# A change to a kernel

A Trainium2 kernel in raw Bass. Each change is traced through the code before it is run; then its result is given, and at the end why.

## The inputs

From the reference program:

~~~python
D_MODEL = 1024
BATCH = 1
SEQ = 256
DEPTH = 2
D_MIX = D_MODEL
HEAD_DIM = 64
A_HEADS = 6
A_DIM = A_HEADS * HEAD_DIM
IDX_HEADS = 4
IDX_DIM = 64
TOPK_MAX = 256
Q_BLOCK = 128
B_HEADS = 6
B_DK = 64
B_DV = 64
B_DIM = B_HEADS * B_DV
HGRN_CHUNK = 64
C_GROUPS = 4
C_DIM = D_MIX - A_DIM - B_DIM
C_GROUP_DIM = C_DIM // C_GROUPS
C_CHUNK = 128
ROPE_THETA = 10000.0
F_DENSE = 2816
N_EXPERTS = 8
TOP_K = 2
F_EXPERT = 3584
N_DENSE = (DEPTH + 1) // 2
N_MOE = DEPTH // 2
EPS = 1e-6
IN_WIDTHS = (A_DIM, HEAD_DIM, HEAD_DIM, IDX_HEADS * IDX_DIM, IDX_DIM, IDX_HEADS, B_HEADS * B_DK, B_HEADS * B_DK, B_HEADS * B_DV, B_HEADS * B_DV, 2 * C_DIM)
IN_DIM = sum(IN_WIDTHS)
NSA_HEADS = 6
NSA_KV_GROUPS = 2
NSA_REP = NSA_HEADS // NSA_KV_GROUPS
N_BRANCH = 3
CMP_LEN = 32
CMP_STRIDE = 16
CMP_HIDDEN = 2 * HEAD_DIM
SEL_BLOCK = 64
SEL_TOP_N = 16
WINDOW = 512
NSA_Q_BLOCK = 32
MLA_HEADS = 5
MLA_Q_RANK = 256
MLA_KV_RANK = 128
MLA_NOPE_DIM = 64
MLA_ROPE_DIM = 32
MLA_V_DIM = 64
def setup_inputs(seed=0):
    out = dict(first_inputs(seed))
    for name, value in second_inputs(seed + 1).items():
        if name != "x":
            out[name + "_2"] = value
    return out
def setup_inputs(seed=0):
    import zlib
    import numpy as np
    out = dict(_drawn_inputs(seed))
    spreads = {}
    factors = {'hgrn_out_norm': 5.238,
     'gmlp_vnorm_g': 7.005,
     'gmlp_vnorm_b': 5.12,
     'gmlp_b_s': 7.888,
     'ln1_gain_2': 2.981,
     'cmp_pos_k_2': 8.0,
     'cmp_pos_v_2': 11.847,
     'mla_q_norm_2': 8.0,
     'mla_kv_norm_2': 8.0,
     'ret_gn_gain_2': 6.437,
     'ln2_gain_2': 4.414}
    for name, (base, spread) in spreads.items():
        noise = np.random.default_rng([zlib.crc32(name.encode()), seed]).standard_normal(out[name].shape)
        drawn = base * np.exp(spread * noise) if base else spread * noise
        out[name] = __import__('jax').numpy.asarray(drawn.astype(out[name].dtype))
    for name, factor in factors.items():
        out[name] = (out[name] * factor).astype(out[name].dtype)
    return out
~~~

## The kernel

This version passes the check below. Parts that the changes do not touch are left out, as marked.

~~~python
from contextlib import ExitStack
import numpy as np
import concourse.bass as bass
from concourse import mybir
F32 = mybir.dt.float32
I32 = mybir.dt.int32
ALU = mybir.AluOpType
ACT = mybir.ActivationFunctionType
AX = mybir.AxisListType.X
P = 128
S = 256
D = 1024
KD = D // P
DEPTH = 2
# ... lines 15 to 19 left out
F_DENSE, F_EXPERT, D_FF, NE = 2816, 3584, 4096, 8
SLOTS, SLOT = 7, 4096
# ... lines 22 to 25 left out
def constants():
    parts = []
# ... lines 28 to 30 left out
    def add(name, a):
        a = np.asarray(a, np.float32)
        a = a.reshape(a.shape[0], -1)
        if a.shape[0] < P:
            a = np.concatenate([a, np.zeros((P - a.shape[0], a.shape[1]), np.float32)])
        CONST[name] = (sum(x.shape[1] for x in parts), a.shape[1])
        parts.append(a)
# ... lines 38 to 54 left out
    def rates(theta, dim, heads, at, width=P):
# ... lines 56 to 87 left out
def vector_rows():
    at = [0, 0, 0]
    for tile, name, rows in ((0, "c", 8), (0, "g_norm_mix", 16), (0, "g_norm_ffn", 16), (0, "g_final", 8),
# ... lines 91 to 94 left out
        VEC_LOADS.append((name, tile, at[tile], rows))
# ... lines 96 to 100 left out
vector_rows()
IN1 = [(0, 512), (512, 836), (836, 1220), (1220, 1604), (1604, 1988), (1988, 2372), (2372, 2884)]
IN2 = [(0, 512), (512, 1024), (1024, 1426), (1426, 1906), (1906, 2226), (2226, 2546), (2546, 2866)]
IN1_ORDER = (4, 3, 2, 1, 6, 0, 5)
# ... lines 105 to 112 stand in the diff
def expert_items(kind, g):
    return [(kind, g, b) for b in range(EXPERT_GROUPS[g][1] // 512)]
def stream_items():
    before = [("ada", 0, i) for i in range(4)]
    experts, after = [], []
    for layer in range(DEPTH):
        out = before
        for i in IN1_ORDER:
            if i == 5:
                out += [("ada", 0, 4), ("ada", 0, 5)] * (layer == 0) + [("gmlp", layer)]
            out.append(("in1", layer, i))
        if layer == 0:
# ... lines 125 to 137 stand in the diff
        experts += expert_items("egate", g) + expert_items("eup", g)
        if g:
            experts += expert_items("edown", g - 1)
    experts += expert_items("edown", n - 1)
    for layer in range(DEPTH):
# ... lines 143 to 145 left out
        for kind in ("sup", "sdown"):
            for i in range(n):
                after += [(kind, layer, i), (kind + "room", layer, i)]
    assert len(experts) % SLOTS == 0
    return before, experts, after
BEFORE, EXPERTS, AFTER = stream_items()
FIRST_EXPERT = len(BEFORE)
FIRST_AFTER = FIRST_EXPERT + NE * len(EXPERTS)
PLACE = {item: n for n, item in enumerate(BEFORE)}
# ... lines 155 to 158 left out
        self.known, self.names, self.last = known, {}, {}
    def up(self, engine, *name):
        self.last[engine] = self.last.get(engine, 0) + 1
        if name:
            assert (engine, *name) not in self.names, name
            self.names[(engine, *name)] = self.last[engine]
        return 1
    def at(self, engine, *name):
        if self.known is None:
            return 1
        return self.known[(engine, *name)]
    def now(self, engine):
        return self.last[engine]
def program(nc, given, out, known, stop=None, dumps=None):
    count = Counts(known)
    up, at, now = count.up, count.at, count.now
    with ExitStack() as ctx:
        def sb(name, shape, dt=F32):
            return ctx.enter_context(nc.sbuf_tensor(name, shape, dt))
        def sem(name):
            return ctx.enter_context(nc.semaphore(name))
# ... lines 180 to 183 left out
        xT = sb("xT", [P, KD, S])
        hT = sb("hT", [P, KD, S])
        mixT = sb("mixT", [P, KD, S])
        cond = sb("cond", [P, KD])
        mods = sb("mods", [P, DEPTH, 48])
# ... lines 189 to 193 left out
        acc = ctx.enter_context(nc.psum_tensor("acc", [P, 4, 512], F32))
        wrk = ctx.enter_context(nc.psum_tensor("wrk", [P, 4, 512], F32))
# ... lines 196 to 212 left out
            return vec[:, t, r + i:r + i + n]
        params_landed = sem("params_landed")
        landed = [sem(f"landed{i}") for i in range(SLOTS)]
        freed_by_pe = sem("freed_by_pe")
# ... lines 217 to 223 stand in the diff
        picked = sem("picked")
        pick_turned = sem("pick_turned")
        pick_ready = sem("pick_ready")
        gathered = sem("gathered")
        tokens_ready = sem("tokens_ready")
        rows_ready = sem("rows_ready")
        scattered = sem("scattered")
        share_added = sem("share_added")
# ... lines 232 to 237 stand in the diff
        first_picked = sem("first_picked")
# ... lines 239 to 245 stand in the diff
            kind = item[0]
# ... lines 247 to 255 stand in the diff
        for n, item in enumerate(BEFORE):
            note(n, item)
        before_experts = dict(counts)
        for i, item in enumerate(EXPERTS):
            note(FIRST_EXPERT + i, item)
        assert counts["pe"] - before_experts["pe"] == FREED
        counts["pe"] += FREED * (NE - 1)
        for i in range(SLOTS):
            s_, v_, d_ = free[FIRST_EXPERT + len(EXPERTS) - SLOTS + i]
            free[FIRST_AFTER - SLOTS + i] = (s_, v_ + d_ * (NE - 1), 0)
        for i, item in enumerate(AFTER):
            note(FIRST_AFTER + i, item)
        def free_of(n):
            return free[n][0], free[n][1]
        def freeing(item):
            assert free[PLACE[item]][0] is freed_by_pe
            return free[PLACE[item]][1]
        def slot_of(item):
            return ring[:, PLACE[item] % SLOTS, :]
        def w_cols(item, width):
            return slot_of(item)[:, 0:KD * width].rearrange("p (k f) -> p k f", k=KD)
        def by_rows(w):
            return w.rearrange("(k p) f -> p k f", p=P)
        g = given
        def loads(item):
# ... lines 281 to 284 left out
            if item[0] == "in2" and item[2] == 0:
                w = by_rows(g["w_in_2"][item[1]])
                v = w_cols(item, 512)
# ... lines 288 to 290 left out
            if kind in ("in1", "in2"):
                a, b = (IN1 if kind == "in1" else IN2)[item[2]]
                w = g["w_in" if kind == "in1" else "w_in_2"][item[1]]
                return [(w_cols(item, b - a), by_rows(w)[:, :, a:b])]
# ... lines 295 to 309 stand in the diff
                return [(v[:, :, h, :], w[:, :, h * (D_FF // 2) + S * item[2]:h * (D_FF // 2) + S * item[2] + S]) for h in range(2)]
            if kind == "sdown":
                v = s.rearrange("p (h t d) -> p h t d", h=2, t=2)
# ... lines 313 to 342 left out
        for n, item in enumerate(BEFORE):
# ... lines 344 to 348 left out
        for i, item in enumerate(AFTER):
# ... lines 350 to 352 left out
        def landing(item):
            n = PLACE[item]
            return landed[n % SLOTS], land[n]
# ... lines 356 to 364 left out
        x_landed, c_landed, rest_landed = sem("x_landed"), sem("c_landed"), sem("rest_landed")
# ... lines 366 to 379 left out
        def body_sync(sp):
# ... lines 381 to 383 left out
            for n, item in enumerate(BEFORE):
# ... lines 385 to 391 left out
                if n >= SLOTS:
                    sp.wait_ge(*free_of(n - SLOTS))
                for place, src in loads(item):
                    sp.dma_start(place, src).then_inc(landed[n % SLOTS], 16)
            if stop is None:
                sources = {"egate": g["moe_w_gate"], "eup": g["moe_w_up"], "edown": g["moe_w_down"]}
                def expert_load(item, n, which):
# ... lines 399 to 401 left out
                    if kind == "edown":
                        f += 512 * b
                        rows = 2 if w == 1024 else 1
                        sp.dma_start(ring[:, n % SLOTS, :].rearrange("p (b x) -> p b x", b=4 // rows),
                                     src[f:f + 512].rearrange("(b p j) d -> p b (j d)", p=P, j=rows)).then_inc(landed[n % SLOTS], 16)
# ... lines 407 to 430 left out
        accv = acc[:, :, :].rearrange("p b (h t) -> p (b h) t", t=S)
# ... lines 432 to 434 left out
        def settle(eng, name, s):
            eng.wait_ge(s, now(name))
# ... lines 437 to 561 left out
        def ada_dve(dve, l, i):
            item = ("ada", l, i)
            w = w_cols(item, 512)
            dve.wait_ge(*landing(item))
            n = 12 * l + i
            if n >= ADA_BY_PE + 2 and n not in LATE_ADA:
                dve.wait_ge(pe_done, at("pe", "ada", n - 2 - len(LATE_ADA) if n - 2 in LATE_ADA else n - 2))
            dst = ada_part(n)
            for k in range(KD):
                if k == 0:
                    ins = dve.tensor_scalar(dst, w[:, k, :], cond[:, k:k + 1], None, ALU.mult)
                else:
                    settle(dve, "dve", dve_done)
                    ins = dve.scalar_tensor_tensor(dst, w[:, k, :], cond[:, k:k + 1], dst, ALU.mult, ALU.add)
                if k < KD - 1:
                    ins.then_inc(dve_done, up("dve"))
                else:
                    ins.then_inc(freed_by_dve, 1)
        def ada_bank(n):
            return wrk[:, 2, 0:48] if n in LATE_ADA else wrk[:, 3, 64 * (n // 12):64 * (n // 12) + 48]
        def ada_pe(pe, l, i):
            n = 12 * l + i
            pe.wait_ge(freed_by_dve, n + 1 - ADA_BY_PE)
            for j in range(4):
                mm = pe.matmul(ada_bank(n)[:, 4 * i + j:4 * i + j + 1], ada_part(n)[:, j * P:(j + 1) * P], ones[:, 0:1],
                               start=True, stop=True)
            mm.then_inc(pe_done, up("pe", "ada", n))
# ... lines 589 to 593 left out
        def ada_end_dve(dve, l, first, last):
            dve.wait_ge(pe_done, at("pe", "ada", 12 * l + last))
            a, b = 4 * first, 4 * last + 4
            dve.tensor_tensor(mods[:, l, a:b], ada_bank(12 * l + last)[:, a:b], columns("b_ada", 48 * l + a, b - a), ALU.add)\
               .then_inc(dve_done, up("dve", "mods", l, last))
            settle(dve, "dve", dve_done)
            if l and first != 4:
                gain_dve(dve, l, 0 if first == 0 else 1)
# ... lines 602 to 624 left out
        def keep_busy_pe(pe, n, bank=acc):
# ... lines 626 to 792 left out
        Z = lambda o, *shape: carve(SCR, o, *shape)
# ... lines 794 to 847 left out
        def att_pe(pe, tag, branches, beside=lambda u: None, late=()):
# ... lines 849 to 860 left out
        def att_dve(dve, tag, branches, beside=lambda u: None):
# ... lines 862 to 909 left out
        def att_act(act, tag, branches, beside=lambda u: None):
# ... lines 911 to 1137 left out
        def kv_pe(pe, l, a):
# ... lines 1139 to 1145 left out
            for t in range(2):
                for turn in range(2):
                    for h in range(2):
                        r = HD * ((h + turn) % 2)
                        mm = pe.matmul(acc[HD * h:HD * h + HD, 2 + r // HD, S * t:S * t + S], r_kT[r:r + HD, 2 * a + t, HD * h:HD * h + HD],
                                       r_pick[4 * a + 2 * h + t][r:r + HD].rearrange("p b v -> p (b v)"), start=True, stop=True,
                                       skip_group_check=True)
# ... lines 1153 to 1257 left out
        def picks_pool(pool, l, a):
            if a == 0:
                pool.wait_ge(dve_done, at("dve", "index", l, 3))
# ... lines 1261 to 1263 left out
            else:
                pool.wait_ge(dve_done, at("dve", "band end", l) if l else at("dve", "mods", 0, 9))
# ... lines 1266 to 1283 left out
        def head_norm_dve(dve, l):
# ... lines 1285 to 1287 left out
            dve.wait_ge(pe_done, at("pe", "o sums", l))
# ... lines 1289 to 1293 left out
            for lo, hi in ((0, 2), (2, 3)):
                n = (hi - lo) * S
                dve.tensor_tensor(mixT[:, 3 + lo:3 + hi, :], r_o[:, lo:hi, :], wrk[:, 1 + lo // 2, 0:n].rearrange("p (a t) -> p a t", t=S), ALU.mult)\
                   .then_inc(dve_done, up("dve", "b out", l) if lo else up("dve"))
        F_ACT = Z(0, 8, S)
        F_SIL = Z(2048, 4, S)
        def tile_base(kind, l):
            return {"dense": 0, "moe": F_DENSE // P, "mlp": F_DENSE // P + NE * UP_TILES + l * (D_FF // P)}[kind]
# ... lines 1302 to 1388 stand in the diff
            return lambda k: mods[:, l, o + k:o + k + 1]
        def gain_col(i):
            return lambda k: gain[:, i, k:k + 1]
        def residual_of(tag):
            return lambda k: (dve_done, at("dve", "residual", tag, k))
        def x_ready(l):
            return residual_of(("ffn", 0)) if l else (lambda k: (act_done, at("act", "x")))
# ... lines 1396 to 1453 left out
        def step1_act(act, l, step):
            n = number1(l, step)
            kind, _, name = step.partition(" ")
            if kind == "p":
                plan, i = plan1_place(l, name)
                if name == "bg0":
                    act.wait_ge(dve_done, at("dve", "index", l, 3))
# ... lines 1461 to 1475 left out
        def block1_pe(pe, l):
# ... lines 1477 to 1502 left out
            def beside(u):
                if u < 3:
                    kv_pe(pe, l, u)
                else:
                    inter_pe(pe, l, u - 3)
            att_pe(pe, tag, branches1(l), beside)
            items = out_items("out1", l)
# ... lines 1510 to 1522 left out
        def block1_act(act, l):
# ... lines 1524 to 1546 left out
            def beside(u):
                if u < 3:
                    kv_act(act, l, u)
# ... lines 1550 to 1590 left out
            def beside(u):
                if 2 <= u < 5:
                    states_dve(dve, l, u - 2)
                elif u == 5:
                    head_sum_dve(dve, l)
# ... lines 1596 to 1646 left out
        MOE = tile_base("moe", 0)
# ... lines 1648 to 1693 left out
                dve.tensor_tensor(m_cmp[2 + t], m_cmp[2 + t], K("before").rearrange("p (a b) -> p a b", a=NE), ALU.mult)\
# ... lines 1695 to 1746 left out
            dve.tensor_tensor(o_same, o_same, K("before").rearrange("p (a b) -> p a b", a=NE), ALU.mult).then_inc(ordered, 1)
# ... lines 1748 to 2368 left out
        STEPS_FIRST = ("p nq0", "p nq1", "p nq2", "p nkc", "p nvc", "p nks", "r nkc", "p nvs0", "p nvs1", "r nks", "p nkw",
                       "r nq0", "p nvw0", "r nq1", "p nvw1", "r nkw", "p ng0", "r nq2", "p ng1", "p cq0", "p cq1")
        BESIDE = (("p ckv", "p kpe"), ("p rq0", "sums"), ("p rq1", "r kpe"), ("p rq2", "r rq0"), ("p rk0", "r rq1"),
# ... lines 2372 to 2432 left out
        def steps_beside(u):
            first = len(STEPS_FIRST) + sum(len(steps) for steps in BESIDE[:u])
            return range(first, first + len(BESIDE[u])) if u < len(BESIDE) else ()
        def branches2(l):
            out = []
            for i, br, g_ in [(i, br, g_) for i in range(3) for br in range(3) for g_ in range(2)]:
# ... lines 2439 to 2447 left out
                out.append(dict(q=q, k=k, v=v, mask=K("cmp_hide") if br == 0 else K("causal"), kind="cmp" if br == 0 else "causal",
                                scale=float(HD) ** -0.5, gate=lambda t, c=3 * h + br: n_gate[:, t, c:c + 1], first=br == 0,
                                last=br == 2, head=2 * i + g_, p0=HD * (h % 2), place=mixT[HD * (h % 2):HD * (h % 2) + HD, h // 2, :],
# ... lines 2451 to 2462 left out
        UPPER = slice(HD, P)
# ... lines 2464 to 2466 left out
        def ret_pe(pe, l):
# ... lines 2468 to 2506 left out
            items = out_items("out2", l)
# ... lines 2508 to 2525 left out
        def ret_dve(dve, l):
            decay = slot_of(("decay", l))[:, 0:5 * 384].rearrange("p (h n) -> p h n", h=5)
            dve.wait_ge(*landing(("decay", l)))
            for h in range(5):
# ... lines 2530 to 2532 left out
                ins = dve.tensor_tensor(t_a[h % 4], wrk[:, h % 4, 0:384], decay[:, h, :], ALU.mult)
                if h < 4:
                    ins.then_inc(dve_done, up("dve", "decayed", l, h))
                else:
                    ins.then_inc(freed_by_dve, 1)
            parts = ((UPPER, slice(0, 1), wrk[UPPER, 2:3, 0:S]),
# ... lines 2539 to 2560 left out
        def late_norm_act(act, tag, x_ready, gain_of):
            for k in range(KD):
                act.wait_ge(*x_ready(k))
                act.activation(late_squares[:, k, :], xT[:, k, :], ACT.Square).then_inc(act_done, up("act", "squares", tag, k))
                act.activation(hT[:, k, :], xT[:, k, :], ACT.Identity, scale=gain_of(k), bias=0.0).then_inc(act_done, up("act", "h", tag, k))
            root_act(act, at("dve", "mean square", tag), ("root", tag), late_rstd)
        def late_norm_pe(pe, tag):
# ... lines 2568 to 2570 left out
            mm.then_inc(pe_done, up("pe", "sum of squares", tag))
        def late_norm_dve(dve, tag):
            dve.wait_ge(pe_done, at("pe", "sum of squares", tag))
            dve.tensor_scalar(late_rstd, wrk[:, 3, 0:S], 1.0 / D, EPS, ALU.mult, ALU.add).then_inc(dve_done, up("dve", "mean square", tag))
            inverse_root_dve(dve, ("root", tag), late_rstd)
            settle(dve, "dve", dve_done)
        N_UP = D_FF // 512
        ALL_ACTS = Z(0, 32, S)
        A4 = ALL_ACTS.rearrange("p (h a) s -> p h a s", h=2)
        z_sums = Z(8448, 2, 4, S)
        z_flat = Z(8448, 2, 1024)
# ... lines 2582 to 2591 stand in the diff
            kind, l, i = mlp_item(l, n)
            return kind + "room", l, i
        def up_blocks(l, i):
            v = slot_of(("sup", l, i)).rearrange("p (k h c) -> p k h c", k=KD, h=2)
            return {(a, b): v[:, 4 * a:4 * a + 4, b, :] for a in range(2) for b in range(2)}
        def down_blocks(l, i):
            v = slot_of(("sdown", l, i)).rearrange("p (h t b m x) -> p h t b m x", h=2, t=2, b=2, m=4)
            return {(a, b): v[:, a, :, b] for a in range(2) for b in range(2)}
        def weight_sum(l, n, i):
            v = slot_of(mlp_room(l, n))[:, (i - 1) * 1024:i * 1024]
# ... lines 2602 to 2612 left out
        def rise_fast_pe(pe, l, i):
            item = ("sup", l, i)
            raw = up_blocks(l, i)
            ts = {n: weight_sum(l, i, n) for n in (1, 2, 3, 4)}
            stationary = {1: raw[0, 0], 2: raw[1, 0], 3: raw[1, 1], 4: ts[4], 5: ts[1], 6: ts[2], 7: ts[3]}
            moving = {1: hT[:, 0:4, 0:P], 2: hT[:, 4:8, 0:P], 3: token_sums[:, 3], 4: hT[:, 4:8, P:S],
                      5: token_sums[:, 0], 6: token_sums[:, 1], 7: token_sums[:, 2]}
            pe.wait_ge(*landing(item))
            for o, x in enumerate(UP_ORDER):
                if i:
                    pe.wait_ge(combined, combined_at(l, i - 1) + LAST_READ[x])
# ... lines 2624 to 2639 left out
            mm.then_inc(freed_by_pe, 2)
        def fall_fast_pe(pe, l, i):
            raw = down_blocks(l, i)
            n = N_UP + i
            ts = {j: weight_sum(l, n, j) for j in (1, 2, 3, 4)}
            sums = act_sums(i)
            stationary = {1: raw[0, 0], 2: raw[1, 0], 3: raw[1, 1], 4: ts[4], 5: ts[1], 6: ts[2], 7: ts[3]}
            low, high = (A4[:, h, 2 * i:2 * i + 2, :] for h in range(2))
            moving = {1: low[:, :, 0:P], 2: high[:, :, 0:P], 3: sums[:, 3], 4: high[:, :, P:S], 5: sums[:, 0], 6: sums[:, 1], 7: sums[:, 2]}
            last = i == N_UP - 1
            pe.wait_ge(*landing(("sdown", l, i)))
            pe.wait_ge(squared, N_UP * l + i + 1)
            for x in LAST_ORDER if last else UP_ORDER:
# ... lines 2653 to 2662 left out
                if i == 0:
                    pe.wait_ge(combined, combined_at(l, N_UP - 1) + LAST_READ[x])
# ... lines 2665 to 2668 left out
                if last and x != LAST_ORDER[-1]:
                    mm.then_inc(fallen, 1)
            mm.then_inc(freed_by_pe, 2)
# ... lines 2672 to 2690 left out
        def weight_sums_dve(dve, l, n):
            room = mlp_room(l, n)
            raw = up_blocks(l, n) if n < N_UP else down_blocks(l, n - N_UP)
            t1, t2, t3, t4 = (weight_sum(l, n, i) for i in (1, 2, 3, 4))
            dve.wait_ge(*landing(mlp_item(l, n)))
            dve.wait_ge(*free_of(PLACE[room] - SLOTS))
            if n < N_UP:
                parts = [(lambda v: v)]
            else:
                parts = [(lambda v: v[:, 0]), (lambda v: v[:, 1])]
            for out_, a, b, wait in ((t1, raw[0, 1], raw[0, 0], 0), (t3, raw[1, 1], raw[0, 1], 0), (t2, raw[1, 1], t1, 1), (t4, raw[1, 0], t2, 3)):
                if wait:
                    dve.wait_ge(weights_summed, weights_at(l, n, wait))
                for part in parts:
                    ins = dve.tensor_tensor(part(out_), part(a), part(b), ALU.subtract)
                ins.then_inc(weights_summed, 1)
        def token_sums_dve(dve, l):
            s1, s2, s3, s4 = (token_sums[:, i] for i in range(4))
# ... lines 2709 to 2716 left out
        def act_sums_dve(dve, l, i):
            s1, s2, s3, s4 = (act_sums(i)[:, j] for j in range(4))
            low, high = (A4[:, h, 2 * i:2 * i + 2, :] for h in range(2))
# ... lines 2720 to 2722 left out
            base = 4 * (N_UP * l + i)
# ... lines 2724 to 2729 left out
        def combine_dve(dve, l, i):
            def two(v):
                return v.rearrange("p (t x) -> p t x", t=2)
            def z_(h, tok):
                return z_sums[:, i % 2].rearrange("p (h t) s -> p h t s", h=2)[:, h, :, tok * P:(tok + 1) * P]
            p2, p5, p6, p7, p3, p4 = (two(up_region(x)) for x in UP_ORDER[1:])
            own = combined_at(l, i)
            first = two(kept[:, i % 2, :])
            v2, v3, v4 = two(u2), two(u3), two(u4)
# ... lines 2739 to 2759 left out
            def four(v):
                return v.rearrange("p (m x) -> p m x", m=4)
# ... lines 2762 to 2765 left out
            def add(out_, a, b):
                dve.tensor_tensor(out_, a, b, ALU.add).then_inc(dve_done, up("dve"))
# ... lines 2768 to 2806 left out
        def block2_pe(pe, l):
# ... lines 2808 to 2819 left out
            def beside(u):
                for n in steps_beside(u):
                    step_pe(pe, l, n)
# ... lines 2823 to 2829 left out
        def block2_act(act, l):
# ... lines 2831 to 2844 left out
            def beside(u):
                for n in steps_beside(u):
                    step_act(act, l, n)
                if u == LATENTS_AT:
                    latent_squares_act(act, l)
                if u == LATENTS_AT + 2:
                    root_act(act, at("dve", "latent mean squares", l), ("latent root", l), l_tmp[:, 0:512])
                if u == SHARED_KEY_AT:
                    shared_key_act(act, l)
# ... lines 2854 to 2857 left out
        def block2_dve(dve, l):
# ... lines 2859 to 2869 left out
            def beside(u):
                if u == LATENTS_AT + 3:
                    latents_dve(dve, l)
                for n in steps_beside(u):
                    step_dve(dve, l, n)
# ... lines 2875 to 2884 left out
        def end_act(act):
            x_ready = residual_of(("mlp", 1))
            for k in range(KD):
                act.wait_ge(*x_ready(k))
                act.activation(end_squares[:, k, :], xT[:, k, :], ACT.Square).then_inc(act_done, up("act"))
# ... lines 2890 to 2898 left out
        def end_pe(pe):
# ... lines 2900 to 2903 left out
            mm.then_inc(pe_done, up("pe", "end sums"))
# ... lines 2905 to 2908 left out
        def end_dve(dve):
            dve.wait_ge(pe_done, at("pe", "end sums"))
# ... lines 2911 to 2920 left out
        def _(sp):
            body_sync(sp)
            for t in range(2):
# ... lines 2924 to 2927 left out
                sp.dma_start(out[0, rows, 512:D], y_tok[:, t, 512:D]).then_inc(out_landed, 16)
            sp.wait_ge(out_landed, 64)
        @block.gpsimd
        def _(pool):
            start_pool(pool)
            for l in range(DEPTH):
                picks_pool(pool, l, 0)
# ... lines 2935 to 2940 stand in the diff
            block1_act(act, 0)
            dense_act(act)
            block1_act(act, 1)
# ... lines 2944 to 2993 left out
~~~

## The check

Each version is built for the chip and then run in the instruction-level simulator with its race detector on. The run must end, and the outputs must be finite and agree with the reference within bounds. A version can fail by a data race, a semaphore race, a deadlock, NaN or inf, wrong values, a read of memory that it has not written, or a refusal by the build. The simulator fills memory that was never written with NaN and refuses most reads of bytes that still belong to an earlier tile.

## Change 1, to the kernel above

~~~diff
--- before.py
+++ after.py
@@ -105,8 +105,12 @@
 ADA_BY_PE = 10
 DENSE_ADA = [(0, 10), (0, 11)] + [(1, i) for i in range(12)]
 LATE_SUMS = range(6, 10)
-def dense_ada(g):
-    return range(3 * g, min(3 * g + 3, len(DENSE_ADA)))
+D_UNITS = (F_DENSE // 256 + 1) // 2
+DENSE_ADA_AT = (0, 1, 3, 4, 6, 7, 9, 10, 11, 12, 13, 14, 15, 16)
+def d_pairs(u):
+    return min(2, F_DENSE // 256 - 2 * u)
+def dense_step(n):
+    return (("sgate", "srise")[n % 2], n // 2) if n < 2 * D_UNITS else ("sfall", n - 2 * D_UNITS)
 def ffn_groups(width):
     return [(f, min(512, width - f)) for f in range(0, width, 512)]
 EXPERT_GROUPS = [(f, min(1024, F_EXPERT - f)) for f in range(0, F_EXPERT, 1024)]
@@ -125,13 +129,10 @@
             out += [("ada", 0, 6), ("ada", 0, 7), ("ada", 0, 8), ("ada", 0, 9)]
         out += [("out1", layer, h) for h in range(2)]
         if layer == 0:
-            groups = ffn_groups(F_DENSE)
-            for g in range(len(groups)):
-                out += [("gate", g), ("up", g)]
-                out += [("ada", *DENSE_ADA[n]) for n in dense_ada(g)]
-                if g:
-                    out.append(("down", g - 1))
-            out.append(("down", len(groups) - 1))
+            for n in range(3 * D_UNITS):
+                kind, u = dense_step(n)
+                out += [(kind, u), (kind + "room", u)]
+                out += [("ada", *DENSE_ADA[i]) for i, step in enumerate(DENSE_ADA_AT) if step == n - 1]
     before.append(("router",))
     n = len(EXPERT_GROUPS)
     for g in range(n):
@@ -217,7 +218,6 @@
         freed_by_dve = sem("freed_by_dve")
         pe_done, act_done = sem("pe_done"), sem("act_done")
         dve_done, pool_done = sem("dve_done"), sem("pool_done")
-        ffn_up = sem("ffn_up")
         ffn_silu = sem("ffn_silu")
         ffn_act = sem("ffn_act")
         ffn_read = sem("ffn_read")
@@ -232,6 +232,9 @@
         ordered = sem("ordered")
         light_turned, light_ready = sem("light_turned"), sem("light_ready")
         general_up = sem("general_up")
+        d_first_sums, d_weight_sums, d_token_sums = sem("d_first_sums"), sem("d_weight_sums"), sem("d_token_sums")
+        d_act_sums_done, d_produced, d_first_kept = sem("d_act_sums_done"), sem("d_produced"), sem("d_first_kept")
+        d_combined, d_fallen = sem("d_combined"), sem("d_fallen")
         weights_summed, tokens_summed, acts_summed = sem("weights_summed"), sem("tokens_summed"), sem("acts_summed")
         produced, first_kept, combined = sem("produced"), sem("first_kept"), sem("combined")
         z_ready, squared, fallen = sem("z_ready"), sem("squared"), sem("fallen")
@@ -239,7 +242,7 @@
         quarters_picked = sem("quarters_picked")
         last_rows, last_weights, last_share = sem("last_rows"), sem("last_weights"), sem("last_share")
         out_landed = sem("out_landed")
-        free, counts = {}, {"pe": 0, "dve": 0, "up": 0}
+        free, counts = {}, {"pe": 0, "dve": 0}
         UP_TILES = F_EXPERT // P
         FREED = len(EXPERTS)
         def note(n, item):
@@ -247,9 +250,6 @@
             if kind == "decay" or (kind == "ada" and item[1:] >= (0, ADA_BY_PE)):
                 counts["dve"] += 1
                 free[n] = (freed_by_dve, counts["dve"], 0)
-            elif kind == "up":
-                counts["up"] += ffn_groups(F_DENSE)[item[-1]][1] // P
-                free[n] = (ffn_up, counts["up"], 0)
             else:
                 counts["pe"] += 1
                 free[n] = (freed_by_pe, counts["pe"], FREED)
@@ -295,15 +295,19 @@
             if kind in ("out1", "out2"):
                 w = g["w_out" if kind == "out1" else "w_out_2"][item[1]]
                 return [(w_cols(item, 512), by_rows(w)[:, :, item[2] * 512:item[2] * 512 + 512])]
-            if kind in ("gate", "up"):
-                f, n = ffn_groups(F_DENSE)[item[1]]
-                return [(w_cols(item, n), by_rows(g["ffn_w_" + kind][0])[:, :, f:f + n])]
-            if kind == "down":
-                f, n = ffn_groups(F_DENSE)[item[1]]
-                return [(s[:, 0:n * KD].rearrange("p (j d) -> p j d", d=D),
-                         g["ffn_w_down"][0, f:f + n].rearrange("(j p) d -> p j d", p=P))]
-            if kind in ("suproom", "sdownroom"):
+            if kind.endswith("room"):
                 return []
+            if kind in ("sgate", "srise"):
+                n, first = P * d_pairs(item[1]), S * item[1]
+                v = s[:, 0:2 * KD * n].rearrange("p (k h c) -> p k h c", k=KD, h=2)
+                w = by_rows(g["ffn_w_gate" if kind == "sgate" else "ffn_w_up"][0])
+                return [(v[:, :, h, :], w[:, :, h * (F_DENSE // 2) + first:h * (F_DENSE // 2) + first + n]) for h in range(2)]
+            if kind == "sfall":
+                t, first = d_pairs(item[1]), S * item[1]
+                v = s[:, 0:2 * t * D].rearrange("p (h t d) -> p h t d", h=2, t=t)
+                w = g["ffn_w_down"][0]
+                return [(v[:, h], w[h * (F_DENSE // 2) + first:h * (F_DENSE // 2) + first + P * t].rearrange("(t p) d -> p t d", p=P))
+                        for h in range(2)]
             if kind == "sup":
                 v = s.rearrange("p (k h c) -> p k h c", k=KD, h=2)
                 w = by_rows(g["w_up_2"][item[1]])
@@ -1302,87 +1306,258 @@
         def group_base(kind, l):
             n_d, n_e, n_m = (len(ffn_groups(w)) for w in (F_DENSE, F_EXPERT, D_FF))
             return {"dense": 0, "moe": n_d, "mlp": n_d + NE * n_e + l * n_m}[kind]
-        def dense_items(g):
-            return ("gate", g), ("up", g), ("down", g)
-        def ffn_up_pe(pe, g, width, items, base, gbase, beside=lambda j: None):
-            f, n = ffn_groups(width)[g]
-            gate, up_ = items
-            for j in range(n // P):
-                i = base + 4 * g + j
-                if i >= 3:
-                    pe.wait_ge(ffn_act, i - 2)
-                for item, lo in ((gate, 0), (up_, S)):
-                    if item is None:
-                        continue
-                    if j == 0:
-                        pe.wait_ge(*landing(item))
-                    w = w_cols(item, n)
-                    for k in range(KD):
-                        if i == 0 and lo == 0:
-                            pe.wait_ge(act_done, at("act", "h", ("ffn", 0), k))
-                        mm = pe.matmul(wrk[:, i % 3, lo:lo + S], w[:, k, j * P:(j + 1) * P], hT[:, k, :],
-                                       start=(k == 0), stop=(k == KD - 1))
-                    if item is gate and j == n // P - 1:
-                        mm.then_inc(freed_by_pe, 1)
-                mm.then_inc(ffn_up, 1)
-                beside(j)
-        def ffn_down_pe(pe, g, width, item, base, gbase, tag):
-            groups = ffn_groups(width)
-            f, n = groups[g]
-            w = slot_of(item)[:, 0:n * KD].rearrange("p (j d) -> p j d", d=D)
-            pe.wait_ge(*landing(item))
-            pe.wait_ge(ffn_act, base + 4 * g + n // P)
-            for m in range(KD):
-                for j in range(n // P):
-                    mm = pe.matmul(accv[:, m, :], w[:, j, m * P:(m + 1) * P], F_ACT[:, 4 * (g % 2) + j, :],
-                                   start=(g == 0 and j == 0 and m % 2 == 0), stop=(g == len(groups) - 1 and j == n // P - 1),
-                                   skip_group_check=True)
-                if g == len(groups) - 1 and m in (1, 3, 5):
-                    mm.then_inc(pe_done, up("pe", "down", tag, m))
-            mm.then_inc(freed_by_pe, 1)
-        def down_wait(tag, item, m):
-            return (freed_by_pe, freeing(item)) if m >= 6 else (pe_done, at("pe", "down", tag, m | 1))
+        D_RISES, D_FALLS = 2 * D_UNITS, D_UNITS
+        DENSE_ACTS = Z(6144, 2, F_DENSE // (2 * P), S)
+        d_zs = [Z(0, 1024), Z(1024, 1024)]
+        d_silu = Z(2048, 1024)
+        d_kept = [Z(3072, S), Z(11776, S)]
+        d_u2, d_u3, d_u4 = (Z(3328 + S * i, S) for i in range(3))
+        d_w2, d_w3, d_w4, d_first = (Z(2048 + 512 * i, 512) for i in range(4))
+        PRODUCT = {1: wrk[:, 0, :], 2: wrk[:, 1, :], 5: wrk[:, 2, :], 6: acc[:, 0, :], 7: acc[:, 1, :], 3: acc[:, 2, :], 4: acc[:, 3, :]}
+        UP_ORDER, LAST_ORDER = (1, 2, 5, 6, 7, 3, 4), (1, 6, 5, 7, 2, 4, 3)
+        LAST_READ = {1: 1, 2: 1, 5: 5, 6: 2, 7: 4, 3: 6, 4: 7}
+        token_sums = mixT[:, :, :].rearrange("p k t -> p (k t)").rearrange("p (s k t) -> p s k t", s=4, k=4)
+        def d_item(n):
+            return dense_step(n)
+        def d_room(n):
+            kind, u = d_item(n)
+            return kind + "room", u
+        def d_unit(n):
+            return n // 2 if n < D_RISES else n - D_RISES
+        def d_blocks(n):
+            u = d_unit(n)
+            t = d_pairs(u)
+            if n < D_RISES:
+                v = slot_of(d_item(n))[:, 0:KD * 2 * t * P].rearrange("p (k h c) -> p k h c", k=KD, h=2)
+                return {(a, b): v[:, 4 * a:4 * a + 4, b, :] for a in range(2) for b in range(2)}
+            v = slot_of(d_item(n))[:, 0:2 * t * D].rearrange("p (h t b m x) -> p h t b m x", h=2, t=t, b=2, m=4)
+            return {(a, b): v[:, a, :, b] for a in range(2) for b in range(2)}
+        def d_weight_sum(n, i):
+            t = d_pairs(d_unit(n))
+            v = slot_of(d_room(n))[:, (i - 1) * 512 * t:i * 512 * t]
+            return v.rearrange("p (k c) -> p k c", k=4) if n < D_RISES else v.rearrange("p (t m x) -> p t m x", t=t, m=4)
+        def d_act_sums(f):
+            t = d_pairs(f)
+            return d_zs[f % 2][:, 0:512 * t].rearrange("p (s t x) -> p s t x", s=4, t=t)
+        def d_z(n):
+            t = d_pairs(d_unit(n))
+            return d_zs[n % 2][:, 0:512 * t].rearrange("p (h t s) -> p h t s", h=2, t=t)
+        def d_acts(u):
+            return DENSE_ACTS[:, :, 2 * u:2 * u + d_pairs(u), :]
+        def d_stationary(n):
+            raw = d_blocks(n)
+            t = {i: d_weight_sum(n, i) for i in (1, 2, 3, 4)}
+            return {1: raw[0, 0], 2: raw[1, 0], 3: raw[1, 1], 4: t[4], 5: t[1], 6: t[2], 7: t[3]}
+        def d_weights_pe(pe, n, x):
+            if x == 5:
+                pe.wait_ge(d_first_sums, 2 * n + 1)
+            if x == 6:
+                pe.wait_ge(d_weight_sums, 2 * n + 1)
+            if x == 7:
+                pe.wait_ge(d_first_sums, 2 * n + 2)
+            if x == 4:
+                pe.wait_ge(d_weight_sums, 2 * n + 2)
+        def dense_rise_pe(pe, n):
+            stationary = d_stationary(n)
+            moving = {1: hT[:, 0:4, 0:P], 2: hT[:, 4:8, 0:P], 3: token_sums[:, 3], 4: hT[:, 4:8, P:S],
+                      5: token_sums[:, 0], 6: token_sums[:, 1], 7: token_sums[:, 2]}
+            pe.wait_ge(*landing(d_item(n)))
+            for x in UP_ORDER:
+                if n:
+                    pe.wait_ge(d_combined, 7 * (n - 1) + LAST_READ[x])
+                d_weights_pe(pe, n, x)
+                if n == 0 and x in (3, 5, 6):
+                    pe.wait_ge(d_token_sums, {5: 1, 6: 3, 3: 4}[x])
+                for t in range(d_pairs(d_unit(n))):
+                    for k in range(4):
+                        if n == 0 and t == 0 and x in (1, 2):
+                            pe.wait_ge(act_done, at("act", "h", ("ffn", 0), k if x == 1 else 4 + k))
+                        mm = pe.matmul(PRODUCT[x][:, t * P:(t + 1) * P], stationary[x][:, k, t * P:(t + 1) * P], moving[x][:, k, :],
+                                       start=(k == 0), stop=(k == 3), skip_group_check=True)
+                if x != UP_ORDER[-1]:
+                    mm.then_inc(d_produced, 1)
+            mm.then_inc(freed_by_pe, 2)
+        def dense_fall_pe(pe, f):
+            n = D_RISES + f
+            stationary, sums = d_stationary(n), d_act_sums(f)
+            low, high = (d_acts(f)[:, h] for h in range(2))
+            moving = {1: low[:, :, 0:P], 2: high[:, :, 0:P], 3: sums[:, 3], 4: high[:, :, P:S], 5: sums[:, 0], 6: sums[:, 1], 7: sums[:, 2]}
+            last = f == D_FALLS - 1
+            pe.wait_ge(*landing(d_item(n)))
+            pe.wait_ge(ffn_act, d_tiles(f))
+            for x in LAST_ORDER if last else UP_ORDER:
+                d_weights_pe(pe, n, x)
+                if x in (3, 5, 6):
+                    pe.wait_ge(d_act_sums_done, 4 * f + {5: 1, 6: 3, 3: 4}[x])
+                if f == 0:
+                    pe.wait_ge(d_combined, 7 * (D_RISES - 1) + LAST_READ[x])
+                for t in range(d_pairs(f)):
+                    for m in range(4):
+                        mm = pe.matmul(PRODUCT[x][:, m * P:(m + 1) * P], stationary[x][:, t, m, :], moving[x][:, t, :],
+                                       start=(f == 0 and t == 0 and m == 0), stop=(last and t == d_pairs(f) - 1), skip_group_check=True)
+                if last and x != LAST_ORDER[-1]:
+                    mm.then_inc(d_fallen, 1)
+            mm.then_inc(freed_by_pe, 2)
+        def d_tiles(u):
+            return 2 * sum(d_pairs(i) for i in range(u + 1))
+        def d_adas(n):
+            return [i for i, step in enumerate(DENSE_ADA_AT) if step == n]
         def dense_pe(pe):
-            n = len(ffn_groups(F_DENSE))
-            for g in range(n + 1):
-                def sums(j):
-                    due = []
-                    if j == 0 and g and len(dense_ada(g - 1)) == 3:
-                        due = [dense_ada(g - 1)[2]]
-                    if j >= 2 and len(dense_ada(g)) > j - 2:
-                        due = [dense_ada(g)[j - 2]]
-                    for n in due:
-                        if n not in LATE_SUMS:
-                            ada_pe(pe, *DENSE_ADA[n])
-                if g < n:
-                    ffn_up_pe(pe, g, F_DENSE, dense_items(g)[:2], 0, 0, sums)
-                if g >= 1:
-                    ffn_down_pe(pe, g - 1, F_DENSE, dense_items(g - 1)[2], 0, 0, ("ffn", 0))
+            for n in range(D_RISES + D_FALLS):
+                for i in d_adas(n - 2):
+                    if i not in LATE_SUMS:
+                        ada_pe(pe, *DENSE_ADA[i])
+                if n == D_RISES + D_FALLS - 1:
+                    for i in d_adas(n - 1):
+                        ada_pe(pe, *DENSE_ADA[i])
+                if n < D_RISES:
+                    dense_rise_pe(pe, n)
+                else:
+                    dense_fall_pe(pe, n - D_RISES)
         def dense_act(act):
-            for i in range(F_DENSE // P):
-                act.wait_ge(ffn_up, i + 1)
-                if i >= 4:
-                    act.wait_ge(ffn_act, i - 3)
-                act.activation(F_SIL[:, i % 4, :], wrk[:, i % 3, 0:S], ACT.Silu).then_inc(ffn_silu, 1)
+            for n in range(D_RISES):
+                w = P * d_pairs(d_unit(n))
+                act.wait_ge(d_produced, 6 * n + 1)
+                act.activation(d_kept[n % 2][:, 0:w], PRODUCT[1][:, 0:w], ACT.Copy).then_inc(d_first_kept, 1)
+                if n % 2:
+                    u = n // 2
+                    act.wait_ge(d_combined, 7 * n)
+                    if u:
+                        act.wait_ge(ffn_act, d_tiles(u - 1))
+                    act.activation(d_silu[:, 0:4 * w], d_zs[0][:, 0:4 * w], ACT.Silu).then_inc(ffn_silu, 2 * d_pairs(u))
+            act.wait_ge(d_fallen, LAST_ORDER.index(1) + 1)
+            act.activation(d_first, PRODUCT[1], ACT.Copy).then_inc(d_first_kept, 1)
+        def dense_pool(pool):
+            for n in range(D_RISES + D_FALLS):
+                raw = d_blocks(n)
+                pool.wait_ge(*landing(d_item(n)))
+                pool.wait_ge(*free_of(PLACE[d_room(n)] - SLOTS))
+                for out_, a, b in ((d_weight_sum(n, 1), raw[0, 1], raw[0, 0]), (d_weight_sum(n, 3), raw[1, 1], raw[0, 1])):
+                    if n < D_RISES:
+                        pool.tensor_tensor(out_, a, b, ALU.subtract).then_inc(d_first_sums, 1)
+                    else:
+                        for t in range(d_pairs(d_unit(n))):
+                            ins = pool.tensor_tensor(out_[:, t], a[:, t], b[:, t], ALU.subtract)
+                        ins.then_inc(d_first_sums, 1)
+        def d_weight_sums_dve(dve, n):
+            raw = d_blocks(n)
+            t1, t2, t4 = (d_weight_sum(n, i) for i in (1, 2, 4))
+            parts = [slice(None)] if n < D_RISES else list(range(d_pairs(d_unit(n))))
+            for out_, a, b, wait in ((t2, raw[1, 1], t1, (d_first_sums, 2 * n + 1)), (t4, raw[1, 0], t2, (d_weight_sums, 2 * n + 1))):
+                dve.wait_ge(*wait)
+                for t in parts:
+                    ins = dve.tensor_tensor(out_[:, t], a[:, t], b[:, t], ALU.subtract)
+                ins.then_inc(d_weight_sums, 1)
+        def d_token_sums_dve(dve):
+            s1, s2, s3, s4 = (token_sums[:, i] for i in range(4))
+            for k in (3, 7):
+                dve.wait_ge(act_done, at("act", "h", ("ffn", 0), k))
+            dve.tensor_tensor(s1, hT[:, 0:4, P:S], hT[:, 4:8, P:S], ALU.add).then_inc(d_token_sums, 1)
+            dve.tensor_tensor(s3, hT[:, 0:4, 0:P], hT[:, 0:4, P:S], ALU.subtract).then_inc(d_token_sums, 1)
+            dve.wait_ge(d_token_sums, 1)
+            dve.tensor_tensor(s2, s1, hT[:, 0:4, 0:P], ALU.subtract).then_inc(d_token_sums, 1)
+            dve.wait_ge(d_token_sums, 3)
+            dve.tensor_tensor(s4, hT[:, 4:8, 0:P], s2, ALU.subtract).then_inc(d_token_sums, 1)
+        def d_act_sums_dve(dve, f):
+            s1, s2, s3, s4 = (d_act_sums(f)[:, j] for j in range(4))
+            low, high = (d_acts(f)[:, h] for h in range(2))
+            dve.wait_ge(ffn_act, d_tiles(D_UNITS - 1) if f == 1 else d_tiles(f))
+            if f >= 2:
+                dve.wait_ge(freed_by_pe, freeing(d_room(D_RISES + f - 2)))
+            dve.tensor_tensor(s1, low[:, :, P:S], high[:, :, P:S], ALU.add).then_inc(d_act_sums_done, 1)
+            dve.tensor_tensor(s3, low[:, :, 0:P], low[:, :, P:S], ALU.subtract).then_inc(d_act_sums_done, 1)
+            dve.wait_ge(d_act_sums_done, 4 * f + 1)
+            dve.tensor_tensor(s2, s1, low[:, :, 0:P], ALU.subtract).then_inc(d_act_sums_done, 1)
+            dve.wait_ge(d_act_sums_done, 4 * f + 3)
+            dve.tensor_tensor(s4, high[:, :, 0:P], s2, ALU.subtract).then_inc(d_act_sums_done, 1)
+        def d_combine_dve(dve, n):
+            t = d_pairs(d_unit(n))
+            def split(v):
+                return v[:, 0:t * P].rearrange("p (t x) -> p t x", t=t)
+            def z_(h, tok):
+                return d_z(n)[:, h, :, tok * P:(tok + 1) * P]
+            p2, p5, p6, p7, p3, p4 = (split(PRODUCT[x]) for x in UP_ORDER[1:])
+            first, v2, v3, v4 = split(d_kept[n % 2]), split(d_u2), split(d_u3), split(d_u4)
+            dve.wait_ge(d_first_kept, n + 1)
+            if n >= 2 and n % 2 == 0:
+                dve.wait_ge(ffn_silu, d_tiles(d_unit(n) - 1))
+            dve.wait_ge(d_produced, 6 * n + 2)
+            dve.tensor_tensor(z_(0, 0), p2, first, ALU.add).then_inc(d_combined, 1)
+            if n + 1 < D_RISES + D_FALLS:
+                d_weight_sums_dve(dve, n + 1)
+            dve.wait_ge(d_produced, 6 * n + 4)
+            dve.tensor_tensor(v2, p6, first, ALU.add).then_inc(d_combined, 1)
+            dve.wait_ge(d_combined, 7 * n + 2)
+            dve.tensor_tensor(v4, p5, v2, ALU.add).then_inc(d_combined, 1)
+            dve.wait_ge(d_produced, 6 * n + 5)
+            dve.tensor_tensor(v3, p7, v2, ALU.add).then_inc(d_combined, 1)
+            dve.wait_ge(d_combined, 7 * n + 4)
+            dve.tensor_tensor(z_(1, 1), p5, v3, ALU.add).then_inc(d_combined, 1)
+            dve.wait_ge(d_produced, 6 * n + 6)
+            dve.tensor_tensor(z_(1, 0), p3, v4, ALU.add).then_inc(d_combined, 1)
+            dve.wait_ge(freed_by_pe, freeing(d_room(n)))
+            dve.tensor_tensor(z_(0, 1), p4, v3, ALU.add).then_inc(d_combined, 1)
+            if n % 2:
+                u = n // 2
+                dve.wait_ge(d_combined, 7 * (n + 1))
+                dve.wait_ge(ffn_silu, d_tiles(u))
+                silu = d_silu[:, 0:512 * t].rearrange("p (h t s) -> p h t s", h=2, t=t)
+                for h in range(2):
+                    ins = dve.tensor_tensor(d_acts(u)[:, h], silu[:, h], d_z(n)[:, h], ALU.mult)
+                ins.then_inc(ffn_act, 2 * t)
+        def dense_end_dve(dve):
+            def four(v):
+                return v.rearrange("p (m x) -> p m x", m=4)
+            x11, x21, x12, x22 = (xT[:, 4 * b:4 * b + 4, tok * P:(tok + 1) * P] for b in range(2) for tok in range(2))
+            p = {x: four(PRODUCT[x]) for x in UP_ORDER}
+            first, v2, v3, v4 = (four(v) for v in (d_first, d_w2, d_w3, d_w4))
+            def add(out_, a, b):
+                dve.tensor_tensor(out_, a, b, ALU.add).then_inc(dve_done, up("dve"))
+            def onto(x, v, m, name=None):
+                for j in range(4):
+                    dve.scalar_tensor_tensor(x[:, j, :], v[:, j, :], mods[:, 0, 40 + m + j:41 + m + j], x[:, j, :], ALU.mult, ALU.add)\
+                       .then_inc(dve_done, up("dve", "residual", ("ffn", 0), m + j) if name else up("dve"))
+            def fallen(x):
+                dve.wait_ge(d_fallen, LAST_ORDER.index(x) + 1)
+            dve.wait_ge(d_first_kept, D_RISES + 1)
+            fallen(6)
+            add(v2, p[6], first)
+            settle(dve, "dve", dve_done)
+            fallen(5)
+            add(v4, p[5], v2)
+            settle(dve, "dve", dve_done)
+            onto(x12, v4, 4)
+            fallen(7)
+            add(v3, p[7], v2)
+            settle(dve, "dve", dve_done)
+            onto(x21, v3, 0)
+            add(v4, p[5], v3)
+            fallen(2)
+            add(v2, p[2], first)
+            settle(dve, "dve", dve_done)
+            onto(x22, v4, 4)
+            onto(x11, v2, 0)
+            fallen(4)
+            onto(x21, p[4], 0, True)
+            dve.wait_ge(freed_by_pe, freeing(d_room(D_RISES + D_FALLS - 1)))
+            onto(x12, p[3], 4, True)
         def dense_dve(dve):
-            groups = ffn_groups(F_DENSE)
-            for g, (f, n) in enumerate(groups):
-                if g >= 2:
-                    dve.wait_ge(freed_by_pe, freeing(("down", g - 2)))
-                for j in range(n // P):
-                    i = 4 * g + j
-                    dve.wait_ge(ffn_silu, i + 1)
-                    dve.tensor_tensor(F_ACT[:, 4 * (g % 2) + j, :], F_SIL[:, i % 4, :], wrk[:, i % 3, S:2 * S], ALU.mult)\
-                       .then_inc(ffn_act, 1)
-                    if j < len(dense_ada(g)):
-                        ada_dve(dve, *DENSE_ADA[dense_ada(g)[j]])
+            d_token_sums_dve(dve)
+            d_weight_sums_dve(dve, 0)
+            for n in range(D_RISES + D_FALLS):
+                if n < D_RISES:
+                    d_combine_dve(dve, n)
+                    if n == D_RISES - 1:
+                        d_act_sums_dve(dve, 0)
+                elif n + 1 < D_RISES + D_FALLS:
+                    d_weight_sums_dve(dve, n + 1)
+                    d_act_sums_dve(dve, n + 1 - D_RISES)
+                for i in d_adas(n):
+                    ada_dve(dve, *DENSE_ADA[i])
             ada_end_dve(dve, 1, 0, 3)
             ada_end_dve(dve, 1, 8, 11)
             ada_end_dve(dve, 0, 10, 11)
-            for m in range(KD):
-                dve.wait_ge(*down_wait(("ffn", 0), ("down", len(groups) - 1), m))
-                dve.scalar_tensor_tensor(xT[:, m, :], accv[:, m, :], mods[:, 0, 40 + m:41 + m], xT[:, m, :], ALU.mult, ALU.add)\
-                   .then_inc(dve_done, up("dve", "residual", ("ffn", 0), m))
+            dense_end_dve(dve)
         def out_items(kind, l):
             return [(kind, l, 0), (kind, l, 1)]
         def mod_col(l, o):
@@ -2582,10 +2757,6 @@
         kept = Z(10496, 2, S)
         u2, u3, u4 = (Z(11008 + S * i, S) for i in range(3))
         w2, w3, w4 = (Z(11008 + 512 * i, 512) for i in range(3))
-        UP_ORDER, LAST_ORDER = (1, 2, 5, 6, 7, 3, 4), (1, 6, 5, 7, 2, 4, 3)
-        LAST_READ = {1: 1, 2: 1, 5: 5, 6: 2, 7: 4, 3: 6, 4: 7}
-        PRODUCT = {1: wrk[:, 0, :], 2: wrk[:, 1, :], 5: wrk[:, 2, :], 6: acc[:, 0, :], 7: acc[:, 1, :], 3: acc[:, 2, :], 4: acc[:, 3, :]}
-        token_sums = mixT[:, :, :].rearrange("p k t -> p (k t)").rearrange("p (s k t) -> p s k t", s=4, k=4)
         def mlp_item(l, n):
             return ("sup", l, n) if n < N_UP else ("sdown", l, n - N_UP)
         def mlp_room(l, n):
@@ -2935,6 +3106,8 @@
                 wide_decays_pool(pool, l)
                 picks_pool(pool, l, 1)
                 picks_pool(pool, l, 2)
+                if l == 0:
+                    dense_pool(pool)
         @block.scalar
         def _(act):
             start_act(act)
~~~

### Trace

1. Hunks in order.
- `D_UNITS` = 6, `d_pairs` = 2,2,2,2,2,1, 12 rise steps and 6 fall steps, `DENSE_ADA_AT`.
- Stream: an item plus a room slot per step, with ada items placed after step n+1's pair.
- `ffn_up` removed; eight `d_*` semaphores added; the "up" count dropped from `note`.
- `loads`: two DMAs per sgate/srise/sfall, none for rooms.
- New dense PE/ACT/Pool/DVE code on `PRODUCT` (wrk 0-2, acc 0-3), `DENSE_ACTS`, `d_zs`, `d_silu`, `d_kept`, `d_u*`, `d_w*`, `token_sums` in mixT.
- Constants moved up; `down_wait`, `ffn_up_pe` and `ffn_down_pe` removed; `dense_pool` added for l == 0.

2. Scratch, in words. `d_zs` 0-2048, `d_silu` 2048-3072, `d_kept[0]` 3072-3328, `d_u*` 3328-4096, `DENSE_ACTS` 2·11·256 = 5632 gives 6144-11776, `d_kept[1]` ends at 12032. `w4` already reaches 12544, so the area suffices. `ada_part` and the `land` counts are left out.

3. Ring. Stream order: s0 r0 s1 r1 ada0 s2 r2 ada1 s3 r3 s4 r4 ada2 s5 r5 ada3, and so on. Call these positions 0-15. Does a slot wait close a cycle?
- r2 (6) needs position −1, an out1 item.
- s3 (8) needs r0, freed at the end of PE rise 0. r3 (9) needs s1.
- r4 (11) needs ada0, freed by DVE after combine 0. ada2 (12) needs s2. s5 (13) needs r2. r5 (14) needs ada1.
- Combine n calls `d_weight_sums_dve(n + 1)`, which needs Pool step n+1, whose slots depend on steps at most n−1 or on earlier adas. Late in the stream each step has three items: s(n+1) needs roughly r(n−2) or ada(n−3), and r(n+1) needs s(n−1).
- `then_inc(freed_by_pe, 2)` frees item and room together, matching two "pe" counts in `note`. The ada at step 16 is listed at n = 17. No cycle appears.

4. `ada_pe`. At step n, PE waits on `freed_by_dve` for the ada of step n−2, and for 16 before step 17; DVE issues those after its own step. DENSE_ADA index i has number 10+i, so `ada_dve` waits for PE ada i−2. For i = 2 at step 3, PE ran index 0 before step 2. For i = 7 (step 10), index 5 (step 7) ran before step 9. For i = 12 (step 15), index 10 (step 13) runs before PE step 15, after fall steps needing only earlier DVE work. `LATE_ADA` is left out; indices 6-9 are skipped as before, and 12, 13 are not late. The ada banks are wrk 3, and wrk 2 only for late ones, which are skipped in `dense_pe`.

5. PSUM reuse across rises. PE step n waits `d_combined` ≥ 7(n−1)+`LAST_READ[x]`. Combine order: 1 reads p2 and first, 2 p6, 3 p5, 4 p7, 5 p5, 6 p3, 7 p4. So 2→1, 6→2, 7→4, 5→5, 3→6, 4→7 agree. Product 1 is read by ACT; DVE op 1 follows `d_first_kept` ≥ n+1, which covers it. Producer waits: `d_produced` 6n+1 (p1), +2 (p2), +4 (p5, p6), +5 (p7), +6 (p3), and `freeing(d_room(n))` for p4. Each read is behind its write.

6. Written-bits in rises. `start=(k == 0)` for t = 1 clears the bank's bits after group t = 0 is complete; the Trainium skill, PSUM — Partial Sum Buffer, states that only bits are cleared, so t = 0's data stays. In falls, `start` is set only at f = t = m = 0; m = 1..3 find clear bits and overwrite, later ones add. During falls `ada_pe` starts groups in wrk 3, a bank outside `PRODUCT`. The sums accumulate correctly.

7. `d_kept[n % 2]`. ACT writes at step n after `d_produced` 6n+1; PE waited `d_combined` ≥ 7(n−1)+1, past both reads of step n−2. Ordered.

8. `d_zs` and `d_silu`. ACT at odd n waits `d_combined` ≥ 7n, all of gate step n−1, then reads `d_zs[0]`; its write of `d_silu` waits `ffn_act` ≥ `d_tiles(u - 1)`. DVE at even n ≥ 2 waits `ffn_silu` before overwriting `d_zs[0]`. Is `d_zs[1]` overwritten at n = 3 while the multiply of n = 1 reads it? Between them DVE at n = 3 waits `d_first_kept` ≥ 4; ACT's copy 3 precedes its `ffn_act` wait. The multiply precedes combine 2's ops in DVE's in-order queue, and DVE waited on `d_combined` 16 and 18, increments from later instructions of the same engine. That closes it. Totals: both counters end at 22 = `tile_base("moe")`.

9. `d_u2..4`. Op 3 waits 7n+2, op 5 waits 7n+4, which covers v4 for op 6 and v3 for op 7. Next step's write of v2 follows wait 7n+4 (readers ops 3, 4). Its write of v4 (op 3) follows wait 7(n+1)+2, past op 6; v3 likewise past op 7.

10. Weight sums. Pool writes t1, t3 after landing and `free_of(room − SLOTS)`; the two ops write disjoint regions and read only landed data, all SBUF. DVE's t2 waits `d_first_sums` 2n+1, inheriting landing and room freedom; t4 waits `d_weight_sums` 2n+1. In falls the increment sits on the last Pool part; each core handles its own partitions in order. Sums are called once per step: 0 first, 1-12 from combines 0-11, 13-17 from n = 12-16. Pool has finished reading the slot before PE's x = 7 wait at 2n+2, and DVE before x = 4, so the free is safe.

11. Act sums. f = 0 writes `d_zs[0]` after `ffn_act` ≥ 4; combine 11 has just waited `ffn_silu` ≥ 22, past ACT's last read. f = 1 writes `d_zs[1]` after `ffn_act` ≥ 22, past the last multiply. f ≥ 2 waits for PE's fall f−2. f = 5 reads `d_acts(5)`, written in combine 11, covered by the same wait at 22.

12. Ending. `d_first` = 3584-4096 overlaps `d_u3`, `d_u4`; ACT writes it after `d_fallen` ≥ 1, after PE waited `d_combined` 84. ACT reads wrk 0 while PE writes other banks. `d_w2` overlaps `d_silu`, dead after `ffn_act` 22. In `dense_end_dve`, `add(v4, p[5], v3)` follows a settle after `onto(x12, v4)`, and `add(v2, p[2], first)` follows the settle after v3. `onto(x21, p[4])` and `onto(x12, p[3])` follow the settle covering their first updates. The named residual increments come last per chunk, after x11 and x22. Each op has at most one PSUM tensor input.

13. Algebra. Products follow Winograd: C11 = P1+P2, U2 = P1+P6, C12 = U2+P5+P3, C22 = U2+P7+P5, C21 = U2+P7+P4 with t4 = B21 − t2 sign-flipped. With t1 = B12−B11, t2 = B22−t1, t3 = B22−B12, and A21 = low K, second tokens in S1-S4, z(1,0), z(0,1), z(1,1) land correctly. In falls b is the output half, so x12 takes mods 44-47 and x21 mods 40-43; the comprehension order (b outer) gives x11, x21, x12, x22 as needed.

14. mixT. `d_token_sums_dve` overwrites it after ACT's h, which derives from the residual after the out1 matmuls; those lines are left out.

15. No fault shows in the printed lines. The riskiest new access is the overwrite of `d_zs[1]` by act sums f = 1, closed by `dve.wait_ge(ffn_act, d_tiles(D_UNITS - 1) if f == 1 ...)`. Residual risk is a race with unseen scratch users such as `ada_part`. The version should pass.

Verdict before the run: it passes the check (chance of passing: 66 in 100).

### Result

The version failed with a data race.

~~~text
PsumBankConflict: PSUM bank conflict (core 0): DVE READ(wrk) and the earlier PE WRITE(wrk) both use PSUM bank 7, partitions 0-31, and nothing orders them: the earlier instruction is PE instruction #1619 and engine DVE is only synchronized with PE instructions through #1559.
Prior Instruction I-4759 :  PE Matmult out=[dt.float32@wrk_set+1643:[[2048, 128], [1, 1]]] in=[dt.float32@const_set+128:[[1709, 128], [1, 1]], dt.float32@scratch_set+12560:[[13200, 128], [1, 128]]] start_tensor_calc=True stop_tensor_calc=True tile_size=(128, 128) tile_position=(0, 0)  update:S[pe_done]++1
Current Instruction I-15290 : DVE TensorTensor wait:S[pe_done]>=103 out=[dt.float32@mods_set+48:[[96, 128], [1, 16]]] in=[dt.float32@wrk_set+1600:[[2048, 128], [1, 16]], dt.float32@vec_set+176:[[384, 128], [1, 16]]] op=AluOpType.add  update:S[dve_done]++1
~~~

## Trying a fix

The DVE read at `wrk` 1600 is bank 3, column 64: `ada_end_dve(dve, 1, 0, 3)`, waiting for ada 15 (`pe_done` 103). The PE write at 1643 is column 64 + 43, so layer 1, i = 10, j = 3: ada 22, in the same bank. `dense_pe` issues ada 22 and 23 before the last fall step. DVE's latest PE knowledge is ada 21, from `ada_dve` of ada 23; 56 matmuls of fall 4 and four of ada 22 give 1559 + 60 = 1619. Formerly DVE's waits on `ffn_silu` for the last group covered both sums; the new `dense_dve` loop has none after them. A repair can order the first reader after ada 23, the last writer. Waiting before all three calls also covers `(0, 10, 11)` and leaves DVE's order unchanged.

~~~diff
--- before.py
+++ after.py
@@ -1555,4 +1555,5 @@
                 for i in d_adas(n):
                     ada_dve(dve, *DENSE_ADA[i])
+            dve.wait_ge(pe_done, at("pe", "ada", 23))
             ada_end_dve(dve, 1, 0, 3)
             ada_end_dve(dve, 1, 8, 11)
~~~

Ada 23 is the last dense sum on PE, so all earlier writes to that bank precede the three reads. It needs only DVE's partial for ada 23, issued in the loop before the new wait, so no cycle appears, and no count changes. The remaining risk is a second fault at the handover to layer 1: residuals 0 to 3 are announced before PE's last product is known to have finished reading scratch, and the next users are left out. Chance of passing: 72 in 100.

The patched version passed the check.

The run confirms that waiting for ada 23 orders the reads and that no further fault shows in the check; the patched version was not run on a chip. It cures the fault, giving up only the start of the first read before ada 22 and 23. The forecast's "It needs only DVE's partial for ada 23" is false: PE also finishes fall 4 first, with its own waits. That `ada_dve` waits for ada 21 rests on the left-out `LATE_ADA`.

## Why change 1 failed

The rule comes from the message and from the Trainium skill, PSUM — Partial Sum Buffer: two engines on one bank × quadrant collide even at disjoint columns, raising an error and mostly corrupting the read. A chip would be harmed if they overlap (not run); ada 23 is released by the DVE instruction just before the read. Besides `ffn_silu`, the old group 5 waited on `freeing(("down", g - 2))`, also later in PE's order than the last sums.

The trace in hindsight. No step visited the `ada_end_dve` calls at the end of `dense_dve`. Step 4 placed the late ada matmuls correctly ("for 16 before step 17") but tested them only for a wait cycle. Step 6 stated, truly for the written-bits, "`ada_pe` starts groups in wrk 3, a bank outside `PRODUCT`", but did not look for a reader of that bank to order. Listing DVE's waits on PE at n = 16 and 17 gives the room of fall 3 and, likely, ada 21, with nothing for 22 or 23. The waits removed with the old `dense_dve` were never listed either. Step 15's "No fault shows in the printed lines" is false. Step 4's "`ada_dve` waits for PE ada i−2" is too broad: the wait is skipped for i = 0, 1 and for `LATE_ADA`, so the i = 7 example likely does not apply. The trace named no second fault, and the patched version met none.

To carry over. When a change moves matmuls later in PE's order, or removes waits of the engine that accesses their bank, list every VectorE or ScalarE access to the same PSUM bank, unchanged lines included, and check that its waits reach the last matmul into that bank × quadrant that can be in flight, not only the one that wrote its columns.
